# Two-layer hybrid transformer with gMLP, gated linear attention, softmax attention, FFN

A Trainium2 kernel in Tile, and a series of changes to it. Each change is traced through the code, then its result is given.

Each of two layers runs gMLP, gated linear attention and softmax attention, merges the three branches through the DRAM buffer `spill`, and then applies an output projection and a convolutional feed-forward part. `merge`, `ada` and `gla_pair` are Python generators whose steps the code interleaves with `drain`; every tile's slot comes from the pool and tag it is taken from. TensorE multiplies high and low parts of split operands into PSUM, ScalarE and VectorE evacuate and split, and weights stream through "wr" tiles. After a layer's first projections PSUM is shared by `psb`, whose "big" tiles take two banks, and `psm`, which in layer 0 holds two one-bank "sm" tiles. `ada` fills the modulation tiles `mods` one column at a time, eight columns to a chunk.

## The inputs

The reference program's inputs, by name, type and shape:

~~~text
x: float32 [1, 512, 1024]
c: float32 [1, 1024]
ctx: float32 [1, 256, 1024]
c_ctx: float32 [1024]
w_ada: float32 [2, 1024, 6144]
b_ada: float32 [2, 6144]
norm1_g: float32 [2, 1024]
norm2_g: float32 [2, 1024]
w_in: float32 [2, 1024, 6432]
q_norm_g: float32 [2, 64]
k_norm_g: float32 [2, 64]
gmlp_norm_g: float32 [2, 512]
w_spatial: float32 [2, 4, 128, 128]
b_spatial: float32 [2, 4, 128]
w_alpha2: float32 [2, 2, 16, 256]
b_alpha: float32 [2, 2, 256]
gla_norm_g: float32 [2, 512]
w_br_a: float32 [2, 512, 1024]
w_br_b: float32 [2, 512, 1024]
w_br_c: float32 [2, 512, 1024]
w_out: float32 [2, 1024, 1024]
w_ffn_up: float32 [2, 1024, 5632]
conv_w: float32 [2, 3, 5632]
conv_b: float32 [2, 5632]
w_ffn_down: float32 [2, 2816, 1024]
final_norm_g: float32 [1024]
~~~

## The kernel

This version passes the check below. Parts that the changes do not touch are left out, as marked.

~~~python
import math
from contextlib import ExitStack
import numpy as np
import concourse.bass as bass
import concourse.tile as tile
from concourse import mybir
from concourse._compat import with_exitstack
F32 = mybir.dt.float32
F32R = mybir.dt.float32r
I32 = mybir.dt.int32
AF = mybir.ActivationFunctionType
ALU = mybir.AluOpType
PSUM = bass.MemoryType.PSUM
P = 128
D = 1024
KT = 8
TX = 512
TC = 256
TA = TX + TC
EPS = 1e-6
HID = 2816
NH = HID // P
GELU_C = 0.7978845608028654
GELU_A = 0.044715
RS2 = 0.7071067811865476
SWAP = [(i + 16) % 32 for i in range(32)]
C_N1, C_N2, C_BADA, C_QG, C_QGP, C_KG, C_KGP, C_GMG, C_BAL, C_GLG, C_CW, C_CB = (
    0, 8, 16, 64, 65, 66, 67, 68, 72, 76, 80, 80 + 132)
C_LAYER = 80 + 132 + 44
C_FNG = 2 * C_LAYER
C_EPS = C_FNG + 8
C_EPS4 = C_EPS + 1
NCV = C_EPS + 2
FB_W = (416, 512, 256)
@with_exitstack
def hybrid_kernel(ctx: ExitStack, tc: tile.TileContext, A: dict, out: bass.AP):
    nc = tc.nc
    V, S, G, TE = nc.vector, nc.scalar, nc.gpsimd, nc.tensor
# ... lines 39 to 41 left out
    def opened(name, bufs=1, **kw):
        cm = tc.tile_pool(name=name, bufs=bufs, **kw)
        return cm, cm.__enter__()
    def close(cm):
        cm.__exit__(None, None, None)
    def T(pl, shape, tag, dt=F32, bufs=None):
        cnt[0] += 1
        return pl.tile(shape, dt, tag=tag, name=f"{ph[0]}__{tag}_{cnt[0]}", **({} if bufs is None else {"bufs": bufs}))
    cp = ctx.enter_context(tc.tile_pool(name="const", bufs=1))
    wp = ctx.enter_context(tc.tile_pool(name="w", bufs=1))
    tp = ctx.enter_context(tc.tile_pool(name="tmp", bufs=1))
    hp = ctx.enter_context(tc.tile_pool(name="h", bufs=1))
    def tmp(w=TA, dt=F32):
        return T(tp, [P, w], "t", dt, bufs=4)
    def ftmp(w=TA, dt=F32):
        return T(tp, [P, w], "f", dt, bufs=2)
# ... lines 58 to 65 left out
    def wload(src, n=D):
        raw = T(wp, [P, D], "wr", bufs=4)
        nc.sync.dma_start(out=raw[:, :n], in_=src)
        return raw
    def ada_load(pl, src, nb):
        w = T(pl, [P, D], "wa", bufs=nb)
        nc.sync.dma_start(out=w, in_=src)
        return w
    def ada_tile(pl, cond, l, j, nb=2):
        w = ada_load(pl, A["w_ada"][l, j], nb)
        for i in range(2):
            junk = T(pl, [P, D], "junk", dt=mybir.dt.bfloat16, bufs=1)
            V.scalar_tensor_tensor(junk, w, 1.0, cond[:, i, :], ALU.mult, ALU.mult, accum_out=mods[l][:, j, i:i + 1])
    def ada(pl, cond, l, chunks, nb=2):
        for ch in chunks:
            for kt in range(KT):
                old, ph[0] = ph[0], f"ada{l}"
                with tc.issue_after(pace[0].ins):
                    ada_tile(pl, cond, l, ch * 8 + kt, nb)
                    if kt == KT - 1:
                        ada_bias(l, ch)
                ph[0] = old
                yield
    def first_mod(psf, k):
        raw = ada_load(condp, A["w_ada0"][k], 6)
        ps = T(psf, [P, 512], "fb")
        for q in range(KT):
            TE.matmul(out=ps[0:2, 0:P], lhsT=condT[:, 0, q, :], rhs=raw[:, q * P:(q + 1) * P],
                      start=(q == 0), stop=(q == KT - 1))
        ada_tile(condp, cond, 0, 8 + k, 6)
# ... lines 96 to 98 left out
        V.scalar_tensor_tensor(amod[:, k, :], m[:, 8 + k, :], 1.0, cv[:, C_N1 + k:C_N1 + k + 1].to_broadcast([P, 2]),
                               ALU.add, ALU.mult)
        shr = T(xin, [2, P], "shr", bufs=2)
        S.copy(out=shr, in_=ps[0:2, 0:P])
        yield
# ... lines 104 to 106 left out
    def ada_bias(l, ch):
        c0 = l * C_LAYER + C_BADA + ch * 8
        m = mods[l][:, ch * 8:ch * 8 + 8, :]
        V.tensor_tensor(out=m, in0=m, in1=cv[:, c0:c0 + 8].unsqueeze(2).to_broadcast([P, 8, 2]), op=ALU.add)
    def drain(gen, n=None):
        while n is None or n > 0:
            if next(gen, "end") == "end":
                return
            if n is not None:
                n -= 1
    def ranges(W):
        return [(0, 0, TX)] if W == TX else [(0, 0, TX), (1, TX, TA)]
    def colmm(ps, lhsT, rhs, W):
        for _, a, b in ranges(W):
            TE.matmul(out=ps[:, a:b], lhsT=lhsT, rhs=rhs[:, a:b], start=True, stop=True)
    def rstd_of(ps, n):
        y0 = tmp()
        S.activation(y0[:, :n], ps, AF.Abs_reciprocal_sqrt, bias=cv[:, C_EPS:C_EPS + 1])
        y2 = tmp()
        S.activation(y2[:, :n], y0[:, :n], AF.Square, scale=RS2)
        V.scalar_tensor_tensor(y2[:, :n], ps, EPS, y2[:, :n], ALU.add, ALU.mult)
        V.scalar_tensor_tensor(y0[:, :n], y2[:, :n], 1.5, y0[:, :n], ALU.subtract, ALU.mult, reverse0=True)
        return y0
    def acc_sq(ss, first, x):
        n = x.shape[-1]
        if first:
            S.activation(ss[:, :n], x, AF.Square)
        else:
            sq = tmp()
            S.activation(sq[:, :n], x, AF.Square)
            V.tensor_tensor(out=ss[:, :n], in0=ss[:, :n], in1=sq[:, :n], op=ALU.add)
    def norm_r(ss, n, psb, tag):
        ps = T(psb, [P, 512], tag)
        TE.matmul(out=ps[:, :n], lhsT=ones[:, 0, :], rhs=ss[:, :n], start=True, stop=True)
        return rstd_of(ps[:, :n], n)
    def htiles():
        return ([T(hp, [P, TA], "hh", F32R, bufs=8) for _ in range(KT)],
                [T(hp, [P, TA], "hl", F32R, bufs=8) for _ in range(KT)])
    def set_amod(l, gcol, scale_ch):
        c = l * C_LAYER + gcol
        V.scalar_tensor_tensor(amod, mods[l][:, scale_ch * 8:scale_ch * 8 + 8, :], 1.0,
                               cv[:, c:c + 8].unsqueeze(2).to_broadcast([P, 8, 2]), ALU.add, ALU.mult)
    def h_tile(l, x, k, rg, r, shift_ch, h):
        i, a, b = rg
        n = b - a
        t = tmp()
        sh = mods[l][:, shift_ch * 8 + k, i:i + 1]
        hi, lo = h[0][k][:, a:b], h[1][k][:, a:b]
        V.scalar_tensor_tensor(t[:, :n], x[:, a:b], amod[:, k, i:i + 1], r[:, :n], ALU.mult, ALU.mult)
        S.activation(hi, t[:, :n], AF.Identity, bias=sh)
        V.scalar_tensor_tensor(lo, t[:, :n], sh, hi.bitcast(F32), ALU.add, ALU.subtract)
    def split(hi, lo, src):
        S.copy(out=hi, in_=src)
        return V.tensor_tensor(out=lo, in0=src, in1=hi.bitcast(F32), op=ALU.subtract)
    def wsplit(raw, n):
        wh = T(wp, [P, 512], "wh", F32R, bufs=4)
        wl = T(wp, [P, 512], "wl", F32R, bufs=4)
        pace[1] = split(wh[:, :n], wl[:, :n], raw)
        return wh, wl
    def wsplits(raw, K):
        return [wsplit(raw[:, k0 * P:min(k0 + 4, K) * P], min(4, K - k0) * P) for k0 in range(0, K, 4)]
    def mm3(ps, w, k, K, hi, lo, rg):
        c = (k % 4) * P
        a_h, a_l = w[k // 4][0][:, c:c + P], w[k // 4][1][:, c:c + P]
        f, e = (k == 0), (k == K - 1)
        for _, a, b in rg:
            TE.matmul(out=ps[:, a:b], lhsT=a_h, rhs=hi[k][:, a:b], start=f, stop=False)
            TE.matmul(out=ps[:, a:b], lhsT=a_h, rhs=lo[k][:, a:b], start=False, stop=False)
        for _, a, b in rg:
            TE.matmul(out=ps[:, a:b], lhsT=a_l, rhs=hi[k][:, a:b], start=False, stop=e)
    def mtile_g(psb, raw, K, hi, lo, rg):
        ps = T(psb, [P, 1024], "big")
        if isinstance(rg, int):
            rg = ranges(rg)
        w = wsplits(raw, K)
        for k in range(K):
            mm3(ps, w, k, K, hi, lo, rg)
            if k % 2 == 1 and k < K - 1:
                yield
        return ps
    def mtile(*a):
        g = mtile_g(*a)
        while True:
            try:
                next(g)
            except StopIteration as e:
                return e.value
    def gelu2(dst, ps, t):
        S.activation(t, ps, AF.Square)
        V.scalar_tensor_tensor(t, t, 1.0 / GELU_A, ps, ALU.add, ALU.mult)
        S.activation(t, t, AF.Tanh, scale=GELU_C * GELU_A)
        V.scalar_tensor_tensor(dst, t, 1.0, ps, ALU.add, ALU.mult)
    spill, xsp = A["spill"], A["xsp"]
    ph[0] = "start"
    cond_cm, condp = opened("cond0")
    x_cm, xin = opened("xin")
    condT = T(xin, [P, 2, KT, 2], "condT")
    nc.sync.dma_start(out=condT[:, 0], in_=A["condT"])
    xres = []
    for k in range(KT):
        t = T(xin, [P, TA], "xin", bufs=8)
        nc.sync.dma_start(out=t, in_=A["xc"][:, k, :])
        xres.append(t)
    S.activation(condT[:, 1], condT[:, 0], AF.Tanh, scale=0.5)
    V.scalar_tensor_tensor(condT[:, 0], condT[:, 1], 1.0, condT[:, 0], ALU.add, ALU.mult)
    V.tensor_scalar(out=condT[:, 0], in0=condT[:, 0], scalar1=0.5, scalar2=None, op0=ALU.mult)
    h = htiles()
    psf_cm, psf = opened("psf0", bufs=8, space=PSUM)
    cond = T(condp, [P, 2, D], "cond")
    onef = T(xin, [P, P], "onef")
    G.memset(onef, 1.0)
    for i in range(2):
        for q0 in (0, 4):
            pc = T(psf, [P, 512], "fb")
            for q in range(q0, q0 + 4):
                dg = T(xin, [P, P], "dg", bufs=8)
                V.tensor_scalar(out=dg, in0=ident, scalar1=condT[:, 0, q, i:i + 1], scalar2=None, op0=ALU.mult)
                TE.matmul(out=pc[:, (q - q0) * P:(q - q0 + 1) * P], lhsT=onef, rhs=dg, start=True, stop=True)
            S.copy(out=cond[:, i, q0 * P:(q0 + 4) * P], in_=pc)
    nc.sync.dma_start(out=A["csp"], in_=cond[0:1])
    sss = [T(psf, [P, 512], "fb") for _ in range(2)]
    for k in range(KT):
        sq = tmp()
        S.activation(sq, xres[k], AF.Square)
        for i, a, b in ranges(TA):
            TE.matmul(out=sss[i][:, :b - a], lhsT=ones[:, 0, :], rhs=sq[:, a:b], start=(k == 0), stop=(k == KT - 1))
    rr = []
    for l in range(2):
        W = TA if l == 0 else TX
        ntx = 6 if l == 0 else 4
        lc = l * C_LAYER
        hh, hl = h
        ph[0] = f"L{l}fb"
        def h_next(k, rg):
            h_tile(l, xres[k], k, rg, rr[rg[0]], 0, h)
        vs_cm, vsp = opened("vst%d" % l, side="right")
        vst = [T(vsp, [P, 256], "vst", F32R, bufs=6) for _ in range(6)]
        qgs = T(vsp, [P, 2], "qgs")
        V.tensor_scalar(out=qgs, in0=cv[:, lc + C_QG:lc + C_QG + 2], scalar1=0.125, scalar2=None, op0=ALU.mult)
        gv_cm, gvp = opened("gv%d" % l, side="right")
        gv = [T(gvp, [P, 512], "gv", bufs=6) for _ in range(6)]
        atok = [T(gvp, [P, 32], "atok", bufs=6) for _ in range(6)]
        al_cm, alp = opened("al%d" % l, side="right")
        wsp = T(alp, [P, 4, P], "wsp")
        G.dma_start(out=wsp, in_=A["wsp"][l])
# ... lines 252 to 255 left out
        def v_part(ps, tok):
            t = tmp()
            gelu2(v2[tok], ps, t[:, :512])
            for g in range(4):
                j = ftmp()
                S.activation(j[:, :P], v2[tok][:, g * P:(g + 1) * P], AF.Square,
                             accum_out=ssv[:, tok * 4 + g:tok * 4 + g + 1])
        if l == 1:
            psf_cm, psf = opened("psf1", bufs=8, space=PSUM)
        order = (0, 1, 2) if l == 0 else (1, 0, 2)
        for gi in order:
            n = FB_W[gi]
            toks = range(ntx if gi == 1 else 6)
            begin = gi == order[0]
            if begin and l == 0:
                ada0 = ada(condp, cond, 0, (2,), 6)
                rr = [rstd_of(sss[i][:, :b - a], b - a) for i, a, b in ranges(TA)]
                fm = [first_mod(psf, k) for k in range(KT)]
                next(fm[0])
                next(fm[1])
                next(fm[0])
            if gi == 2:
                for tk in toks:
# ... lines 279 to 285 left out
                    if tk % 2:
                        S.copy(out=gv[tk][:, 256:512], in_=ps)
                    else:
                        V.tensor_copy(out=gv[tk][:, 256:512], in_=ps)
                continue
            pss = [T(psf, [P, 512], "fb")[:, :n] for _ in toks]
            for k in range(KT):
                if k % 2 == 0:
                    raw = wload(A["w_fb%d" % gi][l, :, k * n:(k + 2) * n], 2 * n)
                if begin and l == 0:
                    if k < 6:
                        next(fm[k + 2])
                    if k < 7:
                        next(fm[k + 1])
                    for rg in ranges(W):
                        h_next(k, rg)
                elif gi == 0 and l == 1:
                    h_next(k, (1, TX, TA))
                wh, wl = wsplit(raw[:, (k % 2) * n:(k % 2 + 1) * n], n)
                if begin and l == 1 and k == 4:
                    rr.append(norm_r(sss[1], TC, psf, "fb"))
# ... lines 307 to 338 left out
        def ytile():
            return T(yp, [P, W], "y", F32R, bufs=12), T(yp, [P, W], "y", F32R, bufs=12)
        ph[0] = f"L{l}gla"
        yc_h, yc_l = [], []
# ... lines 343 to 355 left out
        def gla_decay(pair):
            ep, em, dcs = [], [], []
            for hd in (2 * pair, 2 * pair + 1):
# ... lines 359 to 363 left out
                S.activation(e_, pz[:, :TA], AF.Abs, bias=ba)
                V.tensor_scalar(out=z_, in0=pz[:, :TA], scalar1=ba, scalar2=0.0, op0=ALU.add, op1=ALU.min)
                S.activation(e_, e_, AF.Exp, scale=-1.0)
                ep.append(e_)
# ... lines 368 to 370 left out
            for z_, e_ in zip(em, ep):
# ... lines 372 to 380 left out
                dcs.append(dec)
            return ep, em, dcs
        first = gla_decay(0)
        ph[0] = f"L{l}gmlp"
# ... lines 385 to 387 left out
        V.tensor_scalar(out=ssv[:, :n4], in0=ssv[:, :n4], scalar1=1.0 / P, scalar2=4 * EPS, op0=ALU.mult, op1=ALU.add)
        S.activation(rv[:, :n4], ssv[:, :n4], AF.Abs_reciprocal_sqrt)
        S.activation(rw[:, :n4], rv[:, :n4], AF.Square, scale=RS2)
        V.tensor_tensor(out=rw[:, :n4], in0=rw[:, :n4], in1=ssv[:, :n4], op=ALU.mult)
        V.scalar_tensor_tensor(rv[:, :n4], rw[:, :n4], 1.5, rv[:, :n4], ALU.subtract, ALU.mult, reverse0=True)
        for tk in range(ntx):
            V.tensor_tensor(out=v2[tk].rearrange("p (g c) -> p g c", c=P), in0=v2[tk].rearrange("p (g c) -> p g c", c=P),
                            in1=rv[:, tk * 4:tk * 4 + 4].unsqueeze(2).to_broadcast([P, 4, P]), op=ALU.mult)
        ya_h, ya_l = [], []
        def gmlp_u(g):
            pu = mtile(psb, wload(A["w_u"][l, g]), KT, hh, hl, W)
            u2 = tmp()
            t = tmp()
            gelu2(u2[:, :W], pu[:, :W], t[:, :W])
            return u2
        def gmlp_f(g, u2):
            pf = T(psb, [P, 1024], "big")
            for tk in range(ntx):
                TE.matmul(out=pf[:, tk * P:(tk + 1) * P], lhsT=v2[tk][:, g * P:(g + 1) * P], rhs=wsp[:, g, :],
                          start=True, stop=True)
            f = ftmp()
            V.scalar_tensor_tensor(f[:, :W].rearrange("p (n i) -> p n i", i=P), pf[:, :W].rearrange("p (n i) -> p n i", i=P),
                                   cv[:, lc + C_GMG + g:lc + C_GMG + g + 1],
                                   bsp[:, g, :].unsqueeze(1).to_broadcast([P, ntx, P]), ALU.mult, ALU.add)
            V.scalar_tensor_tensor(f[:, :W], f[:, :W], 0.5, u2[:, :W], ALU.mult, ALU.mult)
            hi, lo = ytile()
            split(hi, lo, f[:, :W])
            ya_h.append(hi)
            ya_l.append(lo)
        prev = None
        for g in range(4):
            u2 = gmlp_u(g)
            if prev is not None:
                gmlp_f(g - 1, prev)
            prev = u2
        gmlp_f(3, prev)
        close(al_cm)
        def merge(name, step, gate, yh, yl, mo):
            for m in range(8):
                old, ph[0] = ph[0], f"L{l}{name}"
                pg = yield from mtile_g(psb, wload(A["w_g"][l, gate * 8 + m]), KT, hh, hl, W)
                ph[0] = f"L{l}{name}"
                th = ftmp()
                S.activation(th[:, :W], pg[:, :W], AF.Tanh, scale=0.5)
                ph[0] = old
                yield
                old, ph[0] = ph[0], f"L{l}{name}"
                if m % 2 == 0:
                    raw = wload(A["w_br"][l, gate * 4 + m // 2])
                if len(mo) > 3:
                    drain(*mo[3])
                py = mtile(psb, raw[:, (m % 2) * 512:(m % 2 + 1) * 512], 4, yh, yl, W)
                pace[0] = V.scalar_tensor_tensor(th[:, :W], th[:, :W], 1.0, py[:, :W], ALU.add, ALU.mult)
                if step > 0:
                    pv = T(mo[0], [P, W], "pv", bufs=1)
                    nc.sync.dma_start(out=pv[:, :W], in_=spill[m, :, :W])
                    V.tensor_tensor(out=th[:, :W], in0=th[:, :W], in1=pv[:, :W], op=ALU.add)
                if step < 2:
                    nc.sync.dma_start(out=spill[m, :, :W], in_=th[:, :W])
                else:
                    hi = T(mo[0], [P, W], "m", F32R, bufs=16)
                    lo = T(mo[0], [P, W], "m", F32R, bufs=16)
                    S.activation(hi, th[:, :W], AF.Identity, scale=0.5)
                    V.scalar_tensor_tensor(lo, th[:, :W], 0.5, hi.bitcast(F32), ALU.mult, ALU.subtract)
                    mo[1].append(hi)
                    mo[2].append(lo)
                ph[0] = old
                yield
        fill = merge("mga", 0, 0, ya_h, ya_l, () if l == 0 else (None, None, None, (ada1, 1)))
        ph[0] = f"L{l}gla"
        gb_cm, gb = opened("glb%d" % l, side="right")
        zb = []
        for i in range(2):
            z = T(gb, [P, 4, P], f"zb{i}")
            G.memset(z, 0.0)
            zb.append(z)
        def gla_pair(pair, dk):
            ep, em, dcs = dk
            pq = mtile(psb, wload(A["w_gq"][l, pair]), KT, hh, hl, W)
            qin, kin = ep, em
            for i in range(2):
                for d in range(2):
                    q_ = ep[i][d * 64:d * 64 + 64, :W]
                    V.scalar_tensor_tensor(q_, pq[i * 64:i * 64 + 64, :W], 0.125, q_, ALU.mult, ALU.mult)
            pk = mtile(psb, wload(A["w_gk"][l, pair]), KT, hh, hl, TA)
            kst = []
            for i in range(2):
                for d in range(2):
                    k_ = em[i][d * 64:d * 64 + 64]
                    V.tensor_tensor(out=k_, in0=pk[i * 64:i * 64 + 64, :TA], in1=k_, op=ALU.mult)
                ks = tmp()
                V.tensor_tensor(out=ks.rearrange("p (c j) -> p c j", j=64),
                                in0=kin[i].rearrange("p (c j) -> p c j", j=64),
# ... lines 481 to 484 left out
            def attend(i):
                for t0, t1 in ((0, 4), (4, 6))[:len(ranges(W))]:
                    n_ = t1 - t0
                    for d in range(2):
# ... lines 489 to 512 left out
            def useg(i, cs_):
                ho = (2 * pair + i) * P
                pu = []
                for par in range(2):
                    pb = T(psm, [P, 512], "sm")
                    for n_, c in enumerate(cs_[par::2]):
                        TE.matmul(out=pb[:, n_ * P:(n_ + 1) * P],
                                  lhsT=kt_[i][par * 64:par * 64 + 64, (c // 2) * P:(c // 2 + 1) * P],
                                  rhs=gv[c // 2][par * 64:par * 64 + 64, ho:ho + P], start=True, stop=True)
                    pu.append(pb)
                return pu
            def step(i, pu, c0, r0, c, cn):
                n_ = (c - c0) // 2
                V.scalar_tensor_tensor(sl[i][r0:r0 + 64, cn, :], sl[i][r0:r0 + 64, c, :], dcs[i][r0:r0 + 64, c:c + 1],
                                       pu[c % 2][r0:r0 + 64, n_ * P:(n_ + 1) * P], ALU.mult, ALU.add)
            def ctx_states(i):
                pu = useg(i, [8, 9, 10, 11])
                for c, cn, c_, cn_ in ((8, 9, 11, 10), (9, 10, 10, 9), (10, 11, 9, 8), (11, 0, 8, 7)):
                    step(i, pu, 8, 0, c, cn)
                    step(i, pu, 8, 64, c_, cn_)
            def x_states(i):
                pu = useg(i, list(range(8)))
                for j in range(7):
                    step(i, pu, 0, 0, j, j + 1)
                    step(i, pu, 0, 64, 7 - j, 6 - j)
            def outp(i):
                hd = 2 * pair + i
# ... lines 540 to 551 left out
                V.tensor_scalar(out=o_s[:, :W], in0=po[:, :W], scalar1=cv[:, lc + C_GLG + hd:lc + C_GLG + hd + 1],
                                scalar2=None, op0=ALU.mult)
                return sq
            def onorm(i, sq):
                p2 = T(psb, [P, 1024], "big")
                colmm(p2, ones[:, 2, :], sq, W)
                r = rstd_of(p2[:, :W], W)
                V.tensor_tensor(out=qin[i][:, :W], in0=qin[i][:, :W], in1=r[:, :W], op=ALU.mult)
            def ogate(i):
                hd = 2 * pair + i
                pr = mtile(psb, wload(A["w_r"][l, hd]), KT, hh, hl, W)
                o_s, th = qin[i], kin[i]
                S.activation(th[:, :W], pr[:, :W], AF.Tanh, scale=0.5)
                V.scalar_tensor_tensor(th[:, :W], th[:, :W], 1.0, pr[:, :W], ALU.add, ALU.mult)
                V.scalar_tensor_tensor(o_s[:, :W], o_s[:, :W], 0.5, th[:, :W], ALU.mult, ALU.mult)
                hi, lo = ytile()
                split(hi, lo, o_s[:, :W])
                yc_h.append(hi)
                yc_l.append(lo)
            ctx_states(0)
            yield
            attend(1)
            x_states(0)
            yield
            ctx_states(1)
            yield
            sq0 = outp(0)
            x_states(1)
            yield
            onorm(0, sq0)
            sq1 = outp(1)
            ogate(0)
            onorm(1, sq1)
            ogate(1)
        for pair in range(2):
            dk = first if pair == 0 else gla_decay(1)
            if pair == 1:
                drain(fill, 4)
            for _ in gla_pair(pair, dk):
                drain(fill, 3)
        drain(fill)
        close(gla_cm)
        close(gb_cm)
        close(gv_cm)
        ph[0] = f"L{l}att"
        yb_h, yb_l = [], []
        att_cm, ap = opened("att%d" % l)
        pre_cm, pp = opened("attp%d" % l)
        cs = T(pp, [P, 2, TX], "cs")
        nc.sync.dma_start(out=cs, in_=A["cs"])
        def qk_rope(ps, W_, g, gp_):
            sq = tmp()
            S.activation(sq[:, :W_], ps[:, :W_], AF.Square)
            sh = tmp()
            V.stream_shuffle(sh[:, :TX], ps[:, :TX], SWAP)
            qn = T(pp, [P, TA], "qn", bufs=2)
            V.scalar_tensor_tensor(qn[:, :TX], ps[:, :TX], g, cs[:, 0, :], ALU.mult, ALU.mult)
            if W_ > TX:
                V.tensor_scalar(out=qn[:, TX:W_], in0=ps[:, TX:W_], scalar1=g, scalar2=None, op0=ALU.mult)
            V.scalar_tensor_tensor(sh[:, :TX], sh[:, :TX], gp_, cs[:, 1, :], ALU.mult, ALU.mult)
            V.tensor_tensor(out=qn[:, :TX], in0=qn[:, :TX], in1=sh[:, :TX], op=ALU.add)
            return qn, sq
        def qk_norm(qn, sq, W_):
            p2 = T(psb, [P, 1024], "big")
            colmm(p2, ones[:, 1, :], sq, W_)
            r = rstd_of(p2[:, :W_], W_)
            V.tensor_tensor(out=qn[:, :W_], in0=qn[:, :W_], in1=r[:, :W_], op=ALU.mult)
# ... lines 619 to 621 left out
        def kstack(kn):
            for i in range(2):
                kk, r = khh[i], slice(i * 64, i * 64 + 64)
                for d in range(2):
                    S.copy(out=kk[d * 64:d * 64 + 64], in_=kn[r])
                V.tensor_tensor(out=kl[r], in0=kn[r], in1=kk[r].bitcast(F32), op=ALU.subtract)
        def qstack(t, qn):
            for i in range(2):
                qs = T(ap, [P, W], "qs", F32R, bufs=8)
                r0, r1 = i * 64, 64 - i * 64
                S.copy(out=qs[r0:r0 + 64], in_=qn[r0:r0 + 64, :W])
                V.tensor_tensor(out=qs[r1:r1 + 64], in0=qn[r0:r0 + 64, :W], in1=qs[r0:r0 + 64].bitcast(F32),
                                op=ALU.subtract)
                qst[t, i] = qs
        fill = merge("mgc", 1, 2, yc_h, yc_l, (ap,))
        pend = None
        for t in range(-1, 4):
            if t < 0:
                ps = mtile(psb, wload(A["w_k"][l]), KT, hh, hl, TA)
                now = qk_rope(ps, TA, cv[:, lc + C_KG:lc + C_KG + 1], cv[:, lc + C_KGP:lc + C_KGP + 1])
            else:
                ps = mtile(psb, wload(A["w_q"][l, t]), KT, hh, hl, W)
                now = qk_rope(ps, W, qgs[:, 0:1], qgs[:, 1:2])
            if pend is not None:
                qk_norm(pend[0], pend[1], TA if t == 0 else W)
                if t == 0:
                    kstack(pend[0])
                else:
                    qstack(t - 1, pend[0])
            pend = now
        drain(fill, 4)
        qk_norm(pend[0], pend[1], W)
        qstack(3, pend[0])
        close(pre_cm)
        drain(fill, 4)
        run_cm, rp = opened("attr%d" % l)
        units = [(t, i, qt) for t in range(4) for i in range(2) for qt in range(ntx)]
        ys, prs, pts = {}, {}, {}
        def keys(qt):
            return [(0, TX), (TX, TA)] if qt < 4 else [(TX, TA)]
        def scores(u):
            t, i, qt = u
            r0, q0 = i * 64, qt * P
            kr = keys(qt)
            c0 = kr[0][0]
            qs = qst[t, i]
            ps = T(psb, [P, 1024], "big")
            for a, b in kr:
                TE.matmul(out=ps[:, a:b], lhsT=qs[:, q0:q0 + P], rhs=khh[i][:, a:b], start=True, stop=False)
                TE.matmul(out=ps[:, a:b], lhsT=qs[r0:r0 + 64, q0:q0 + P], rhs=kl[r0:r0 + 64, a:b], start=False, stop=True)
            st = T(rp, [P, 4], "st", bufs=4)
            V.reduce_max(out=st[:, 0:1], in_=ps[:, c0:TA], axis=mybir.AxisListType.X, negate=True)
            pr = T(rp, [P, TA], "pr", bufs=2)
            S.activation(pr[:, c0:TA], ps[:, c0:TA], AF.Exp, bias=st[:, 0:1], accum_out=st[:, 1:2])
            V.reciprocal(out=st[:, 2:3], in_=st[:, 1:2])
            V.tensor_scalar(out=pr[:, c0:TA], in0=pr[:, c0:TA], scalar1=st[:, 2:3], scalar2=None, op0=ALU.mult)
            prs[u] = pr
        def turn(u):
            t, i, qt = u
            k0, qq = keys(qt)[0][0] // P, qt % 2
            if qq == 0:
                pts[t, i, qt // 2] = (T(rp, [P, 6, 256], "pt", F32R, bufs=4), T(rp, [P, 6, 256], "pt", F32R, bufs=4))
            pth, ptl = pts[t, i, qt // 2]
            pr = prs.pop(u)
            for ka in range(k0, 6, 3) if k0 == 0 else (k0,):
                kb = min(ka + 3, 6)
                pt = T(psm, [P, 512], "sm")
                for kt in range(ka, kb):
                    TE.transpose(pt[:, (kt - ka) * P:(kt - ka + 1) * P], pr[:, kt * P:(kt + 1) * P], ident)
                src = pt[:, :(kb - ka) * P].rearrange("p (k q) -> p k q", q=P)
                split(pth[:, ka:kb, qq * P:(qq + 1) * P], ptl[:, ka:kb, qq * P:(qq + 1) * P], src)
        def weigh(u):
            t, i, qt = u
            qh = qt // 2
            k0 = keys(qt)[0][0] // P
            r0, r1 = i * 64, 64 - i * 64
            pth, ptl = pts.pop((t, i, qh))
            pv = T(psm, [P, 512], "sm")
            for kt in range(k0, 6):
                vv = vst[kt][:, i * P:(i + 1) * P]
                TE.matmul(out=pv[:, :256], lhsT=vv, rhs=pth[:, kt, :], start=(kt == k0), stop=False)
                TE.matmul(out=pv[:, :256], lhsT=vv, rhs=ptl[:, kt, :], start=False, stop=(kt == 5))
            if t not in ys:
                ys[t] = T(rp, [P, W], "yraw", bufs=1)
            y = ys[t]
            yo = T(rp, [P, 256], "yo", bufs=1)
            S.copy(out=yo[r0:r0 + 64], in_=pv[r1:r1 + 64, :256])
            V.tensor_tensor(out=y[r0:r0 + 64, qh * 256:qh * 256 + 256], in0=pv[r0:r0 + 64, :256],
                            in1=yo[r0:r0 + 64], op=ALU.add)
            if i == 1 and qt == ntx - 1:
                hi, lo = ytile()
                split(hi, lo, y)
                yb_h.append(hi)
                yb_l.append(lo)
        nu = len(units)
        due = 0.0
        mo = []
        fill_b = merge("mgb", 2, 1, yb_h, yb_l, mo)
        for s in range(nu + 4):
            if s < nu:
                scores(units[s])
            if 0 <= s - 2 < nu:
                turn(units[s - 2])
            if s < nu:
                due += 36 / nu
                while due >= 1.0:
                    if next(fill, "end") == "end":
                        drain(fill_b, 1)
                    due -= 1.0
            if 0 <= s - 4 < nu and units[s - 4][2] % 2 == 1:
                weigh(units[s - 4])
        drain(fill)
        close(run_cm)
        close(att_cm)
        close(vs_cm)
        if l == 0:
            cond_cm, condp = opened("cond1", side="right")
            cond = T(condp, [P, 2, D], "cond")
            nc.sync.dma_start(out=cond, in_=A["csp"][0].partition_broadcast(P))
            ada0 = ada(condp, cond, 0, (4, 3, 5))
            ada1 = ada(condp, cond, 1, (1, 0, 2, 4, 3, 5))
        ph[0] = f"L{l}mgb"
        mp_cm, mp = opened("m%d" % l, side="right")
        mh, ml = [], []
        mo += [mp, mh, ml, (ada0, 2) if l == 0 else (ada1, 1)]
        drain(fill_b)
        close(yp_cm)
        ph[0] = f"L{l}wo"
        x_cm, xpool = opened("x%d" % l)
        xm = [T(xpool, [P, W], "x", bufs=8) for _ in range(KT)]
        rgs = ranges(TA) if l == 0 else [(0, 0, 256), (0, 256, 512)]
        set_amod(l, C_N2, 4)
        h = htiles()
        def resid(m, ps, rg, gate_ch, x0):
            i, a, b = rg
            pace[0] = V.scalar_tensor_tensor(xm[m][:, a:b], ps[:, a:b], mods[l][:, gate_ch * 8 + m, i:i + 1], x0, ALU.mult, ALU.add)
        rr = []
        def two_parts(src, K, ah, al, done, ll, shift_ch):
            sss = [T(xpool, [P, TX], "ss", bufs=2) for _ in rgs]
            kept = {}
            for n_, rg in enumerate(rgs):
                for x_, m in enumerate(range(KT) if n_ == 0 else (7, 6, 0, 1, 2, 3, 4, 5)):
                    w = kept.pop(m, None) or wsplits(wload(src(m), K * P), K)
                    if n_ == 0 and m >= 6:
                        kept[m] = w
                    ps = T(psb, [P, 1024], "big")
                    for k in range(K):
                        mm3(ps, w, k, K, ah, al, [rg])
                    done(n_, rg, m, ps)
                    acc_sq(sss[n_], x_ == 0, xm[m][:, rg[1]:rg[2]])
                    if n_ == 1 and x_ == 1:
                        rr[:] = [norm_r(sss[0], rgs[0][2] - rgs[0][1], psm, "sm")]
                    if n_ == 1 and 2 <= x_ < 6:
                        for k in (2 * x_ - 4, 2 * x_ - 3):
                            if ll is None:
                                final(rgs[0], rr[0], k)
                            else:
                                h_tile(ll, xm[k], k, rgs[0], rr[0], shift_ch, h)
            return sss[1]
        def wo_done(n_, rg, m, ps):
            _, a, b = rg
            x0 = ftmp()
            nc.sync.dma_start(out=x0[:, a:b], in_=A["xc"][:, m, a:b] if l == 0 else xsp[m, :, a:b])
            resid(m, ps, rg, 2, x0[:, a:b])
        ss1 = two_parts(lambda m: A["w_o"][l, m], KT, mh, ml, wo_done, l, 3)
        close(mp_cm)
        ph[0] = f"L{l}ffn"
        ff_cm, fp = opened("ffn%d" % l, side="right")
        acts = {}
        def up_half(j, half, pu=None):
            jj = half * NH + j
            if pu is None:
                pu = mtile(psb, wload(A["w_up"][l, jj]), KT, h[0], h[1], W)
            ac = T(fp, [P, W], "ac", bufs=4)
            cwt = [cv[:, lc + C_CW + tap * 44 + jj:lc + C_CW + tap * 44 + jj + 1] for tap in range(3)]
            S.activation(ac, pu[:, :W], AF.Identity, bias=cv[:, lc + C_CB + jj:lc + C_CB + jj + 1], scale=cwt[1])
            for _, a, b in ranges(W):
                V.scalar_tensor_tensor(ac[:, a + 1:b], pu[:, a:b - 1], cwt[0], ac[:, a + 1:b], ALU.mult, ALU.add)
                pace[0] = V.scalar_tensor_tensor(ac[:, a:b - 1], pu[:, a + 1:b], cwt[2], ac[:, a:b - 1], ALU.mult, ALU.add)
            return ac
        def up(j):
            pus = [None, None]
            if j == 0:
                pus = [T(psb, [P, 1024], "big") for _ in range(2)]
                ws = [wsplits(wload(A["w_up"][l, half * NH]), KT) for half in range(2)]
                for n_, rg in enumerate(rgs):
                    for i in range(2):
                        for k in range(KT):
                            mm3(pus[i], ws[i], k, KT, h[0], h[1], [rg])
                        if n_ == 0 and i == 0:
                            rr.append(norm_r(ss1, rgs[1][2] - rgs[1][1], psm, "sm"))
                            for k in range(KT):
# ... lines 814 to 819 left out
            V.scalar_tensor_tensor(th[:, :W], th[:, :W], 0.5, v_, ALU.mult, ALU.mult)
            hi = T(fp, [P, W], "act", F32R, bufs=18)
            lo = T(fp, [P, W], "act", F32R, bufs=18)
            split(hi, lo, th[:, :W])
            acts[j] = (hi, lo)
            drain(ada0 if l == 0 else ada1, 1)
        groups = [(0, 8), (8, 16), (16, 22)]
        for gi, (g0, g1) in enumerate(groups):
            for j in range(g0, g1):
                if j not in acts:
                    up(j)
            if g1 < NH:
# ... lines 832 to 834 left out
            last = g1 == NH
            if last and l == 0:
                h = htiles()
                set_amod(1, C_N1, 1)
            def final(rg, r, k):
                _, a, b = rg
                x_ = xm[k][:, a:b]
                V.scalar_tensor_tensor(x_, x_, cv[:, C_FNG + k:C_FNG + k + 1], r[:, :b - a], ALU.mult, ALU.mult)
                nc.sync.dma_start(out=out[:, k, a:b], in_=x_)
            def down_done(n_, rg, m, ps):
                resid(m, ps, rg, 5, xm[m][:, rg[1]:rg[2]])
                if l == 0 and n_ == 0:
                    nc.sync.dma_start(out=xsp[m], in_=xm[m][:, :TX])
# ... lines 848 to 871 left out
def _mt(w):
    L, K, M = w.shape
    return np.ascontiguousarray(
        w.reshape(L, K // P, P, M // P, P).transpose(0, 3, 2, 1, 4).reshape(L, M // P, P, K))
def _pc(v):
    return v.reshape(-1, P).T
def _layout(I):
    I = {k: np.asarray(v) for k, v in I.items()}
    L = 2
    f32 = np.float32
    A = {}
# ... lines 883 to 920 left out
    for l in range(L):
        cols += [_pc(I["norm1_g"][l]), _pc(I["norm2_g"][l]), _pc(I["b_ada"][l])]
        for n in ("q_norm_g", "k_norm_g"):
            g = I[n][l]
            cols += [np.tile(g, 2)[:, None], np.tile(g[sw], 2)[:, None]]
# ... lines 926 to 946 left out
    A["cs"] = np.ascontiguousarray(np.stack([np.tile(np.cos(ang), (2, 1)), np.tile(np.sin(ang) * sgn, (2, 1))],
# ... lines 948 to 953 left out
def kernel(**inputs):
# ... lines 955 to 958 left out
    A = {}
    for n, a in arrays.items():
        A[n] = nc.dram_tensor(n, a.shape, mybir.dt.from_np(a.dtype), kind="ExternalInput").ap()
    A["spill"] = nc.dram_tensor("spill", (KT, P, TA), F32, kind="Internal").ap()
    A["csp"] = nc.dram_tensor("csp", (1, 2, D), F32, kind="Internal").ap()
    A["xsp"] = nc.dram_tensor("xsp", (KT, P, TX), F32, kind="Internal").ap()
    o = nc.dram_tensor("outT", (P, KT, TX), F32, kind="ExternalOutput").ap()
# ... lines 966 to 972 left out
~~~

## The check

Each version is built for the chip and then run in the instruction-level simulator with its race detector on. The run must end, and the outputs must be finite and agree with the reference within bounds. A version can fail by a data race (a PSUM bank conflict among them), a semaphore race, a deadlock, NaN or inf, wrong values, a read of memory that it has not written, or a refusal by the build. The simulator fills memory that was never written with NaN and refuses most reads of bytes that still belong to an earlier tile. Tile gives a tile its slot at its first write; tiles of one tag take their slots in the order in which the code first writes them, while other ready work may be reordered; a deadlock over slots is found when the kernel is built.

## Change 1, to the kernel above

~~~diff
--- before.py
+++ after.py
@@ -422,8 +422,10 @@
             prev = u2
         gmlp_f(3, prev)
         close(al_cm)
-        def merge(name, step, gate, yh, yl, mo):
+        def merge(name, step, gate, yh, yl, mo=None, side=None):
             for m in range(8):
+                if side is not None:
+                    drain(*side)
                 old, ph[0] = ph[0], f"L{l}{name}"
                 pg = yield from mtile_g(psb, wload(A["w_g"][l, gate * 8 + m]), KT, hh, hl, W)
                 ph[0] = f"L{l}{name}"
@@ -434,8 +436,6 @@
                 old, ph[0] = ph[0], f"L{l}{name}"
                 if m % 2 == 0:
                     raw = wload(A["w_br"][l, gate * 4 + m // 2])
-                if len(mo) > 3:
-                    drain(*mo[3])
                 py = mtile(psb, raw[:, (m % 2) * 512:(m % 2 + 1) * 512], 4, yh, yl, W)
                 pace[0] = V.scalar_tensor_tensor(th[:, :W], th[:, :W], 1.0, py[:, :W], ALU.add, ALU.mult)
                 if step > 0:
@@ -453,7 +453,7 @@
                     mo[2].append(lo)
                 ph[0] = old
                 yield
-        fill = merge("mga", 0, 0, ya_h, ya_l, () if l == 0 else (None, None, None, (ada1, 1)))
+        fill = merge("mga", 0, 0, ya_h, ya_l, None, None if l == 0 else (ada1, 1))
         ph[0] = f"L{l}gla"
         gb_cm, gb = opened("glb%d" % l, side="right")
         zb = []
@@ -588,7 +588,7 @@
             if pair == 1:
                 drain(fill, 4)
             for _ in gla_pair(pair, dk):
-                drain(fill, 3)
+                drain(fill, 4)
         drain(fill)
         close(gla_cm)
         close(gb_cm)
@@ -715,18 +715,15 @@
                 yb_l.append(lo)
         nu = len(units)
         due = 0.0
-        mo = []
-        fill_b = merge("mgb", 2, 1, yb_h, yb_l, mo)
         for s in range(nu + 4):
             if s < nu:
                 scores(units[s])
             if 0 <= s - 2 < nu:
                 turn(units[s - 2])
             if s < nu:
-                due += 36 / nu
+                due += 40 / nu
                 while due >= 1.0:
-                    if next(fill, "end") == "end":
-                        drain(fill_b, 1)
+                    drain(fill, 1)
                     due -= 1.0
             if 0 <= s - 4 < nu and units[s - 4][2] % 2 == 1:
                 weigh(units[s - 4])
@@ -743,8 +740,8 @@
         ph[0] = f"L{l}mgb"
         mp_cm, mp = opened("m%d" % l, side="right")
         mh, ml = [], []
-        mo += [mp, mh, ml, (ada0, 2) if l == 0 else (ada1, 1)]
-        drain(fill_b)
+        for _ in merge("mgb", 2, 1, yb_h, yb_l, (mp, mh, ml), (ada0, 2) if l == 0 else (ada1, 1)):
+            pass
         close(yp_cm)
         ph[0] = f"L{l}wo"
         x_cm, xpool = opened("x%d" % l)
~~~

The change gives `merge` a `side` argument drained at the top of each `m`, raises two `drain` rates for `fill`, and runs the "mgb" merge whole after attention. Two things are to be checked: whether `ada0` and `ada1` have written every `mods` chunk before its first reader, and whether a suspended `merge` leaves `gla_pair` the "big", "f", "wh" and "wl" slots it needs.

In layer 0 `ada0` is rebuilt for chunks `(4, 3, 5)`; `ada` yields once per column, and `ada_bias` precedes each eighth yield. "mgb" runs `drain(*side)` with `(ada0, 2)` for eight `m`: 16 columns, chunks 4 and 3, before `set_amod(l, C_N2, 4)`. Chunk 5 stays with `up`. In layer 1 "mga" and "mgb" advance `ada1` eight steps each, ahead of the same readers as in the kernel above. The chunks are written in time.

Of these tags a suspended `merge` holds at most `pg` in "big", two "wh" and two "wl", or `th` in one of two "f" slots. An `mtile` in `gla_pair` takes one "big", two "wh" and two "wl". Four of each split tag exist, and `up` keeps two "big" tiles at once, so `psb` has them.

During attention `yc` holds eight "y" slots and `yb` four, so the pair of `t` 2 needs "mgc" finished. Its last 32 steps end at `s` 38 in layer 0 (39 · 40/48 = 32.5), before `weigh(units[35])` at 39; in layer 1 at 25, before 27.

Verdict: it passes the check.

Result: the version passed the check.

## Change 2, on top of change 1

~~~diff
--- before.py
+++ after.py
@@ -588,7 +588,7 @@
             if pair == 1:
                 drain(fill, 4)
             for _ in gla_pair(pair, dk):
-                drain(fill, 4)
+                drain(fill, 3)
         drain(fill)
         close(gla_cm)
         close(gb_cm)
~~~

The change lowers from 4 to 3 the steps of `fill` run at each yield of `gla_pair`. Two things are to be checked: whether the closing `drain(fill)` finishes every "mga" step before `gla_cm`, `gb_cm` and `gv_cm` close, and whether the new suspension points of `merge` leave enough "big", "f", "wh" and "wl" slots for `gla_pair` and `gla_decay`.

`drain(fill)` without a count calls `next` until "end", and it stands before `close(gla_cm)`, `close(gb_cm)` and `close(gv_cm)`. "mga" has 40 steps, five for each of eight `m`; a slower rate only moves steps later. It therefore ends there in both layers, with all eight `drain(*side)` calls of layer 1.

At any of its five suspension points `merge` holds, of these tags, at most `pg` in "big" with two "wh" and two "wl", or `th` in one of two "f" slots. An `mtile` in `gla_pair` adds one "big", two "wh" and two "wl": 2 + 2 fits the four, and `up` keeps two "big" tiles at once, so `psb` has two. `gla_decay` finds `merge` suspended at the same step as in the kernel above, whose count is also 3.

The eight `ya` tiles and pair 0's four fill the twelve "y" slots, so `split` in pair 1's `ogate` waits for `py` of `m` 7. That wait keeps `qin`, while `pr` has already been read; `py` of `m` 7 is written before pair 1's `ogate`, at the last yield of `gla_pair`, and releases `ya`.

Verdict: it passes the check.

Result: the version passed the check.

## Change 3, on top of change 2

~~~diff
--- before.py
+++ after.py
@@ -715,13 +715,15 @@
                 yb_l.append(lo)
         nu = len(units)
         due = 0.0
+        mo = []
+        fill_b = merge("mgb", 2, 1, yb_h, yb_l, mo)
         for s in range(nu + 4):
             if s < nu:
                 scores(units[s])
             if 0 <= s - 2 < nu:
                 turn(units[s - 2])
             if s < nu:
-                due += 40 / nu
+                due += 32 / nu
                 while due >= 1.0:
                     drain(fill, 1)
                     due -= 1.0
~~~

The change creates an empty `mo` and a second "mgb" generator `fill_b` before the attention loop, and lowers the rate of `fill` from 40 to 32 steps. Two things are to be checked: whether `fill` is exhausted before `close(att_cm)` and before "mgb" reads `spill`, and whether only the later "mgb" loop, with its own tuple, executes the body of that merge.

`drain(fill)` stands after the attention loop and ahead of `close(att_cm)` and the "mgb" loop, so each "mgc" store to `spill` precedes its load. `fill_b` is a generator; the loop advances `fill` alone, and the later `merge` has its own tuple. Both places hold; tag "y" does not.

In layer 0 `nu` is 48. "mgc" has 40 steps, 8 before the loop, so `py` of `m` 7 comes no earlier than `s` 47, after `scores(units[47])`. At `s` 39 `weigh(units[35])` ends `t` 2, and `split` wants another "y" slot: eight `yc` and four `yb` tiles hold all twelve. `yc` is released only after that `py`.

The waiting `split` keeps the one "yraw" slot. Unit 37 stalls on it, keeping "yo" and an "sm" tile; unit 39 stalls on "yo" with the second "sm". `turn(units[42])` gets none, so units 42 and 43 keep both "pr". `scores` of units 44 to 47 need four "big" tiles; six banks give three. `py` queues behind the fourth, closing the circle.

Verdict: it deadlocks.

Result: the version deadlocked.

~~~text
DeadlockException: Deadlock detected!
Tile L0att__y_984_5505 (needed by I-5507, InstTensorCopy from kernel.py::159) is waiting for a slot of tag 'y' of pool 'y0' (bufs=12); all of that tag's slots are held by L0gla__y_558_3273, L0gla__y_559_3274, L0gla__y_569_3349, L0gla__y_570_3350, L0mga__y_438_2348, L0mga__y_439_2349, L0mga__y_449_2424, L0mga__y_450_2425, L0mgc__y_783_4530, L0mgc__y_784_4531, L0mgc__y_889_5035, L0mgc__y_890_5036.
Tile L0att__yraw_1004_5602 (needed by I-5605, InstTensorTensor from kernel.py::709) is waiting for a slot of tag 'yraw' of pool 'attr0' (bufs=1); all of that tag's slots are held by L0mgc__yraw_904_5108.
[cut]
~~~

## Change 4, to the kernel above

~~~diff
--- before.py
+++ after.py
@@ -434,8 +434,6 @@
                 old, ph[0] = ph[0], f"L{l}{name}"
                 if m % 2 == 0:
                     raw = wload(A["w_br"][l, gate * 4 + m // 2])
-                if len(mo) > 3:
-                    drain(*mo[3])
                 py = mtile(psb, raw[:, (m % 2) * 512:(m % 2 + 1) * 512], 4, yh, yl, W)
                 pace[0] = V.scalar_tensor_tensor(th[:, :W], th[:, :W], 1.0, py[:, :W], ALU.add, ALU.mult)
                 if step > 0:
~~~

The change removes from `merge` the two lines that drain the generator held in `mo[3]` before each `py` tile. Two things are to be checked: whether `ada0` has written chunks 4 and 3 of `mods[0]` before `set_amod` and `h_tile` read them in layer 0, and whether `ada1` has written each chunk of `mods[1]` before its reader in layer 1.

After attention, layer 0 sets `ada0 = ada(condp, cond, 0, (4, 3, 5))`. `ada` is a generator, so `ada_tile` writes a column only when `next` reaches it. `mo += [mp, mh, ml, (ada0, 2) if l == 0 else (ada1, 1)]` still stores the pair, but `merge` now reads only `mo[0]`, `mo[1]` and `mo[2]`. `drain(fill_b)` therefore finishes the eight `m` and advances `ada0` by 0 columns instead of 16. The following lines close `yp_cm` and take the `xm` tiles, and then `set_amod(l, C_N2, 4)` reads `mods[0][:, 32:40, :]`. The earlier `ada0` covered only chunk 2. VectorE reads columns of `mods[0]` that nothing has written.

Chunk 3, columns 24 to 31, is missing too, but `h_tile` reads it later, inside `two_parts`.

In layer 1 the pair `(ada1, 1)` is no longer drained in "mga" and "mgb" either, 16 columns of `mods[1]`. Any reader this leaves without its columns is met after the first fault, because layer 0's `set_amod` comes before any line of layer 1.

Verdict: it reads memory that it has not written, or goes out of bounds.

Result: the version read memory that it had not written, or went out of bounds.

~~~text
RuntimeError: Attempt to read data for sbuf tensor init__mods0_4_75 (id: 9) accessed memory that's uninitialized
~~~

## Change 5, to the kernel above

~~~diff
--- before.py
+++ after.py
@@ -163,7 +163,13 @@
         wl = T(wp, [P, 512], "wl", F32R, bufs=4)
         pace[1] = split(wh[:, :n], wl[:, :n], raw)
         return wh, wl
-    def wsplits(raw, K):
+    def wsplits(raw, K, keep=None):
+        if keep is not None:
+            hi, lo = [T(*keep[:3], F32R, bufs=keep[3])[:, :K * P] for _ in range(2)]
+            cuts = [(a, min(a + 512, K * P)) for a in range(0, K * P, 512)]
+            for a, b in cuts:
+                split(hi[:, a:b], lo[:, a:b], raw[:, a:b])
+            return [(hi[:, a:b], lo[:, a:b]) for a, b in cuts]
         return [wsplit(raw[:, k0 * P:min(k0 + 4, K) * P], min(4, K - k0) * P) for k0 in range(0, K, 4)]
     def mm3(ps, w, k, K, hi, lo, rg):
         c = (k % 4) * P
@@ -181,7 +187,7 @@
         w = wsplits(raw, K)
         for k in range(K):
             mm3(ps, w, k, K, hi, lo, rg)
-            if k % 2 == 1 and k < K - 1:
+            if k < K - 1:
                 yield
         return ps
     def mtile(*a):
@@ -208,6 +214,8 @@
         nc.sync.dma_start(out=t, in_=A["xc"][:, k, :])
         xres.append(t)
     S.activation(condT[:, 1], condT[:, 0], AF.Tanh, scale=0.5)
+    warm = T(xin, [P, 2], "warm")
+    S.activation(warm, condT[:, 1, 0, :], AF.Abs_reciprocal_sqrt)
     V.scalar_tensor_tensor(condT[:, 0], condT[:, 1], 1.0, condT[:, 0], ALU.add, ALU.mult)
     V.tensor_scalar(out=condT[:, 0], in0=condT[:, 0], scalar1=0.5, scalar2=None, op0=ALU.mult)
     h = htiles()
~~~

The change adds an optional `keep` path to `wsplits`, makes `mtile_g` yield after every `k` but the last, and adds a `warm` activation at the start. Two things are to be checked: whether `merge`, suspended at the new points, leaves other work enough "big", "f", "wh" and "wl" slots, and whether the unchanged `drain` counts finish each merge before its pools close and its `spill` is read.

`mtile_g` splits all its weights before its first matmul, so a `merge` suspended after any `k` holds one "big", at most two "wh" and two "wl", as after an odd `k`. Another `mtile` adds two and two; four exist, and `th` is one "f". That place holds.

`merge` now yields 7 + 2 = 9 times per `m`, 72 in all. In layer 0 "mgc" gets 8 steps before the attention loop and 36 in it, stopping after `th` of `m` 4. `drain(fill)` does the rest before the pools close, but `py` of `m` 4 to 7 is written after `scores(units[47])`.

At `s` 39 `weigh(units[35])` needs a "y" slot; eight `yc` and four `yb` tiles hold all twelve, and `yc` leaves only after `py` of `m` 7. Its `split` keeps the one "yraw". Unit 37 stalls, keeping "yo" and an "sm"; unit 39 stalls on "yo" with the second "sm". `turn(units[42])` stops, both "pr" stay taken, and `scores` of units 44 to 47 want four "big" tiles where six banks give three. `py` of `m` 4 waits behind them: deadlock.

Verdict: it deadlocks.

Result: the version deadlocked.

~~~text
DeadlockException: Deadlock detected!
Tile L0mgc__pv_1044_5713 (needed by I-5714, InstDMACopy from kernel.py::451) is waiting for a slot of tag 'pv' of pool 'att0' (bufs=1); all of that tag's slots are held by L0mgc__pv_1033_5618.
Tile L0mgc__y_961_5277 (needed by I-5279, InstTensorCopy from kernel.py::159) is waiting for a slot of tag 'y' of pool 'y0' (bufs=12); all of that tag's slots are held by L0gla__y_422_2209, L0gla__y_423_2210, L0gla__y_433_2285, L0gla__y_434_2286, L0mga__y_523_2938, L0mga__y_524_2939, L0mga__y_534_3014, L0mga__y_535_3015, L0mgc__y_772_4411, L0mgc__y_773_4412, L0mgc__y_867_4845, L0mgc__y_868_4846.
Tile L0mgc__yraw_976_5344 (needed by I-5347, InstTensorTensor from kernel.py::717) is waiting for a slot of tag 'yraw' of pool 'attr0' (bufs=1); all of that tag's slots are held by L0mgc__yraw_882_4912.
[cut]
~~~
